# A change to a kernel

A Trainium2 kernel in Tile. Each change is traced through the code before it is run; then its result is given, and at the end why.

## The inputs

From the reference program:

~~~python
D_MODEL = 1024
BATCH = 1
SEQ = 256
DEPTH = 1
HEAD_DIM = 64
RWKV_HEADS = 8
RWKV_WIDTH = RWKV_HEADS * HEAD_DIM
MOBA_HEADS = 8
MOBA_WIDTH = MOBA_HEADS * HEAD_DIM
DECAY_LORA = 64
AAA_LORA = 64
GATE_LORA = 160
MOBA_BLOCK = 256
MOBA_TOPK = 3
Q_CHUNK = 64
ROT_DIM = HEAD_DIM // 4
ROPE_THETA = 500000.0
D_FF = 2816
CONV_WIDTH = 3
NORM_EPS = 1e-6
GN_EPS = 64e-5
N_BRANCH = 2
RWKV_IN = 3 * RWKV_WIDTH + DECAY_LORA + AAA_LORA + GATE_LORA
MOBA_IN = 3 * MOBA_WIDTH
GATE_IN = N_BRANCH * D_MODEL
IN_COLS = RWKV_IN + MOBA_IN + GATE_IN
kernel_name = 'hybrid_rwkv7_moba_convffn_block'
_drawn_inputs = setup_inputs
def setup_inputs(seed: int = 0) -> dict:
    key = jax.random.key(seed)
    ks = iter(jax.random.split(key, 32))
    L = DEPTH
    f32 = jnp.float32
    def nrm(shape, scale):
        return jax.random.normal(next(ks), shape, f32) * scale
    def unif(shape, lo, hi):
        return jax.random.uniform(next(ks), shape, f32, lo, hi)
    x = nrm((BATCH, SEQ, D_MODEL), 1.0)
    positions = jnp.broadcast_to(jnp.arange(SEQ, dtype=jnp.int32), (BATCH, SEQ))
    return {
        'x': x,
        'positions': positions,
        'norm1_g': 1.0 + nrm((L, D_MODEL), 0.02),
        'w_in': nrm((L, D_MODEL, IN_COLS), D_MODEL ** -0.5),
        'rwkv_mu': unif((L, RWKV_IN), 0.0, 1.0),
        'w_decay_up': nrm((L, DECAY_LORA, RWKV_WIDTH), 0.5 * DECAY_LORA ** -0.5),
        'decay_bias': unif((L, RWKV_WIDTH), -6.5, -1.5),
        'w_aaa_up': nrm((L, AAA_LORA, RWKV_WIDTH), 0.5 * AAA_LORA ** -0.5),
        'aaa_bias': nrm((L, RWKV_WIDTH), 0.1),
        'w_gate_up': nrm((L, GATE_LORA, RWKV_WIDTH), GATE_LORA ** -0.5),
        'rwkv_k_k': 0.85 + nrm((L, RWKV_WIDTH), 0.05),
        'rwkv_k_a': 1.0 + nrm((L, RWKV_WIDTH), 0.05),
        'rwkv_r_k': nrm((L, RWKV_HEADS, HEAD_DIM), 0.1),
        'rwkv_ln_g': 1.0 + nrm((L, RWKV_WIDTH), 0.02),
        'rwkv_ln_b': nrm((L, RWKV_WIDTH), 0.02),
        'q_norm_g': 1.0 + nrm((L, HEAD_DIM), 0.02),
        'k_norm_g': 1.0 + nrm((L, HEAD_DIM), 0.02),
        'w_branch_a': nrm((L, RWKV_WIDTH, D_MODEL), RWKV_WIDTH ** -0.5),
        'w_branch_b': nrm((L, MOBA_WIDTH, D_MODEL), MOBA_WIDTH ** -0.5),
        'w_out': nrm((L, D_MODEL, D_MODEL), D_MODEL ** -0.5),
        'norm2_g': 1.0 + nrm((L, D_MODEL), 0.02),
        'w_ffn_up': nrm((L, D_MODEL, 2 * D_FF), D_MODEL ** -0.5),
        'ffn_conv_w': nrm((L, CONV_WIDTH, D_FF), CONV_WIDTH ** -0.5),
        'ffn_conv_b': nrm((L, D_FF), 0.02),
        'w_ffn_down': nrm((L, D_FF, D_MODEL), D_FF ** -0.5),
    }
def setup_inputs(seed=0):
    import zlib
    import numpy as np
    out = dict(_drawn_inputs(seed))
    spreads = {}
    factors = {'norm1_g': 3.945,
     'w_decay_up': 8.0,
     'aaa_bias': 4.131,
     'rwkv_k_k': 30.566,
     'rwkv_k_a': 2.938,
     'rwkv_ln_g': 60.685,
     'rwkv_ln_b': 57.073,
     'q_norm_g': 29.251,
     'k_norm_g': 28.695,
     'norm2_g': 11.317,
     'ffn_conv_b': 16.134}
    for name, (base, spread) in spreads.items():
        noise = np.random.default_rng([zlib.crc32(name.encode()), seed]).standard_normal(out[name].shape)
        drawn = base * np.exp(spread * noise) if base else spread * noise
        out[name] = jnp.asarray(drawn.astype(out[name].dtype))
    for name, factor in factors.items():
        out[name] = (out[name] * factor).astype(out[name].dtype)
    return out
~~~

## The kernel

This version passes the check below. Parts that the changes do not touch are left out, as marked.

~~~python
import math
from contextlib import ExitStack
import numpy as np
import concourse.bass as bass
import concourse.tile as tile
from concourse import mybir
F32 = mybir.dt.float32
F32R = mybir.dt.float32r
I32 = mybir.dt.int32
AF = mybir.ActivationFunctionType
OP = mybir.AluOpType
AX = mybir.AxisListType
PSUM = bass.MemoryType.PSUM
DRAM = bass.MemoryType.DRAM
S = 256
D = 1024
H = 8
N = 64
CW = 512
DFF = 2816
RWKV_IN = 1824
MOBA0 = RWKV_IN
GATE0 = RWKV_IN + 3 * CW
ROT = 16
HALF = 8
NORM_EPS = 1e-6
GN_EPS = 64e-5
SLACK = {"chain": 1.7, "att": 1.4, "lv1": 2.5, "gn": 2.0}
DEC = math.exp(-0.5)
NEG = -3.0e38
def body(tc, x, positions, norm1_g, w_in, rwkv_mu, w_decay_up, decay_bias, w_aaa_up,
# ... lines 32 to 36 left out
    with ctx:
        cst = ctx.enter_context(tc.tile_pool(name="cst", bufs=1))
        wp = ctx.enter_context(tc.tile_pool(name="wp", bufs=1))
        sb = ctx.enter_context(tc.tile_pool(name="sb", bufs=1))
        ps = ctx.enter_context(tc.tile_pool(name="ps", bufs=1, space=PSUM))
        dr = ctx.enter_context(tc.tile_pool(name="dr", bufs=1, space=DRAM))
        joined = [False]
        NB4, NRAW, NHI, NLO = 10, 4, 4, 3
        def b8(name, shape):
            return sb.tile(shape, F32, name=name, tag="b8", bufs=5)
        def b4(name, shape=(128, 4, 256), dt=F32):
            return sb.tile(list(shape), dt, name=name, tag="b4", bufs=NB4)
        def by(name, shape=(128, 4, 256), dt=F32):
            return cst.tile(list(shape), dt, name=name, tag="by", bufs=4)
        def t1(name, shape=(128, 256), dt=F32):
            return sb.tile(list(shape), dt, name=name, tag="c1", bufs=8)
        def b2(name, shape, dt=F32):
            return sb.tile(shape, dt, name=name, tag="b2", bufs=9)
        def acc(name="acc"):
            return ps.tile([128, 512], F32, name=name, tag="acc", bufs=3)
        def chp(name="ch"):
            return ps.tile([128, 512], F32, name=name, tag="ch", bufs=3)
        def atp(name="at"):
            return ps.tile([128, 512], F32, name=name, tag="at", bufs=2)
        xr = x.rearrange("b s d -> (b s) d")
        def load_x(eng):
            xs = []
            for t in range(2):
                xt = b4("x").rearrange("p a b -> p (a b)")
                for cs in (slice(0, 512), slice(512, 1024)):
                    eng[t].dma_start(xt[:, cs], xr[t * 128:(t + 1) * 128, cs])
                xs.append(xt)
            return xs
        def rows(ap, n):
            return ap.rearrange("o d -> (o d)").rearrange("(n c) -> n c", c=128)
        p0 = t1("p0", (8, 128))
        p1 = t1("p1", (43, 128))
        p2 = t1("p2", (96, 128))
        mu1 = rwkv_mu[0]
        rk1 = r_k[0].rearrange("h n -> (h n)").rearrange("(n c) -> n c", c=128)
        x_sb = load_x((nc.sync, nc.sync))
        nc.scalar.dma_start(p0, rows(norm1_g, 8))
        first_low = []
        AR = b8("AR", [128, 16, 2, 64])
        ones = cst.tile([128, 512], mybir.dt.bfloat16, name="ones")
        jp = t1("jp", (128, 128), I32)
        jl = t1("jl", (128, 2, 64), I32)
        ident = cst.tile([128, 128], F32, name="ident")
        eps1 = cst.tile([128, 2], F32, name="eps1")
        warm = cst.tile([128, 1], F32, name="warm")
        gmask = cst.tile([128, 128], F32, name="gmask")
        bones = cst.tile([128, 128], F32, name="bones")
        rowf = cst.tile([128, 1], F32, name="rowf")
        cmask = cst.tile([128, 128], F32, name="cmask")
        rst = cst.tile([128, 4 * S], mybir.dt.bfloat16, name="rst")
        def late_consts():
            pool.memset(rst, 1.0)
            pool.memset(rst.rearrange("p (c i) -> p c i", i=64)[:, :, 0:1], 0.0)
            pool.memset(wgu[0:96, 1], 0.0)
            pool.memset(bones, 0.0)
            for q in range(2):
                pool.memset(bones[64 * q:64 * q + 64, 64 * q:64 * q + 64], 1.0)
            pool.tensor_scalar(gmask[:, 0:64], jl[:, 0], 0.0, None, op0=OP.is_gt)
            pool.tensor_scalar(gmask[:, 64:128], jl[:, 1], 0.0, None, op0=OP.is_ge)
            pool.tensor_scalar(cmask, jp, 0.0, NEG, op0=OP.is_gt, op1=OP.mult)
        def masks():
            dve.tensor_reduce(rowf, ident.rearrange("p (a b c) -> p a b c", a=4, b=2)[:, :, 1, :],
                              axis=AX.XY, op=OP.add)
        par = cst.tile([128, 51], F32, name="par")
        cpar = cst.tile([128, 96], F32, name="cpar")
        G1, MU, DB, AB, KK_, KA, RK, LG, LB = 0, 8, 23, 27, 31, 35, 39, 43, 47
        omm = cst.tile([128, 15], F32, name="omm")
        omka = cst.tile([128, 4], F32, name="omka")
        pts = []
        def params_turned():
            pe.transpose(pts[0][:, 0:43], p1, ident[:43, :43])
        def late_params():
            pt = pts[0]
            dve.tensor_copy(par[:, 8:51], pt[:, 0:43])
            dve.tensor_scalar(omm, par[:, MU:MU + 15], -1.0, 1.0, op0=OP.mult, op1=OP.add)
            dve.tensor_scalar(omka, par[:, KA:KA + 4], -1.0, 1.0, op0=OP.mult, op1=OP.add)
        def mlp_params():
            pt = atp("pt")
            pe.transpose(pt[:, 0:96], p2, ident[:96, :96])
            dve.tensor_copy(cpar, pt[:, 0:96])
        def col(i):
            return par[:, i:i + 1]
        wdu = cst.tile([128, CW], F32, name="wdu")
        wgu = cst.tile([128, 2, CW], F32, name="wgu")
        gqk = cst.tile([128, 2, 64], F32, name="gqk")
        posi = sb.tile([128, 2], I32, name="posi")
        loads, at_ = [], 0
        for r, n in ((mu1[0:1792].rearrange("(n c) -> n c", c=128), 14),
                     (mu1[1696:1824].rearrange("(n c) -> n c", c=128), 1),
                     (rows(decay_bias, 4), 4), (rows(aaa_bias, 4), 4), (rows(k_k, 4), 4), (rows(k_a, 4), 4),
                     (rk1, 4), (rows(ln_g, 4), 4), (rows(ln_b, 4), 4)):
            loads.append((p1[at_:at_ + n], r))
            at_ += n
        loads += [(wdu[0:64], w_decay_up[0]), (wdu[64:128], w_aaa_up[0]),
                  (wgu[:, 0], w_gate_up[0, 0:128]), (wgu[96:128, 1], w_gate_up[0, 128:160])]
        for i, g in enumerate((q_norm_g, k_norm_g)):
            loads.append((gqk[:, i], bass.AP(tensor=g.tensor, offset=g.offset, ap=[[0, 128], [1, 64]])))
        loads.append((posi, positions[0].rearrange("(t p) -> p t", p=128)))
        loads += [(p2[0:66], conv_w[0].rearrange("w (n c) -> (w n) c", c=128)), (p2[66:88], rows(conv_b, 22)),
                  (p2[88:96], rows(norm2_g, 8))]
        def small_loads(n):
            for _ in range(n):
                nc.gpsimd.dma_start(*loads.pop(0))
        last_exp, last_tanh = [], []
        trig = cst.tile([128, 2, 2, HALF], F32, name="trig")
        def rope_tables():
            ang = sb.tile([128, 2, 2, HALF], F32, name="ang")
            posf = sb.tile([128, 2], F32, name="posf")
            dve.tensor_copy(posf, posi)
            inv = sb.tile([128, HALF], F32, name="inv")
# ... lines 152 to 156 left out
            turns = sb.tile([128, 2, 2, HALF], F32, name="turns")
            MAGIC = 12582912.0
# ... lines 159 to 168 left out
            dve.tensor_scalar(ang[:, 1], ang[:, 1], math.pi / 2, None, op0=OP.add)
            dve.tensor_scalar(ang, ang, 3.1415925, -3.1415925, op0=OP.min, op1=OP.max)
            with tc.issue_after(last_exp[-1]):
                act.activation(trig, ang, AF.Sin)
        queue, raws, halves, ready = [], [], [], []
        skipped = [0]
        def load_next(first=False, early=False):
            if skipped[0]:
                skipped[0] -= 1
            elif queue:
                ap = queue.pop(0)
                k, c = ap.shape[1], ap.shape[2]
                raw = b4("raw", (128, 1024)) if early else wp.tile([128, 1024], F32, name="raw", tag="raw", bufs=NRAW)
                rv = raw[:, :k * c].rearrange("p (k c) -> p k c", k=k)
                for ks in ((slice(0, 2), slice(2, 4)) if first else (slice(0, k),)):
                    nc.sync.dma_start(rv[:, ks], ap[:, ks])
                raws.append((raw, k, c))
        nhi = [0]
        def split_hi():
            if raws:
                nhi[0] += 1
                eng = act
                raw, k, c = raws.pop(0)
                hi = wp.tile([128, 1024], F32R, name="whi", tag="whi", bufs=NHI)
                if eng is act:
                    act.copy(hi[:, :k * c], raw[:, :k * c])
                else:
                    eng.tensor_copy(hi[:, :k * c], raw[:, :k * c])
                halves.append((raw, hi, k, c))
        def split_lo(eng=dve):
            if halves:
                raw, hi, k, c = halves.pop(0)
                n = k * c
                lo = wp.tile([128, 1024], F32R, name="wlo", tag="wlo", bufs=NLO)
                eng.tensor_tensor(lo[:, :n], raw[:, :n], hi[:, :n].bitcast(F32), op=OP.subtract)
                ready.append((hi[:, :n].rearrange("p (k c) -> p k c", k=k),
                              lo[:, :n].rearrange("p (k c) -> p k c", k=k)))
                load_next()
        def weights(n=1):
            w = ready.pop(0)
            for _ in range(n):
                split_lo()
                split_hi()
            return w
        win = w_in[0].rearrange("(k p) c -> p k c", p=128)
        def run(gen):
            for _ in gen:
                pass
        def wst(o, n, xh, xl):
            nk, k0 = xh.shape[1], 0
            while k0 < nk:
                wh, wl = weights()
                kb = wh.shape[1]
                for m in range(n):
                    om, ms = o[:, m * 256:m * 256 + 256], slice(m * 128, m * 128 + 128)
                    for k in range(kb):
                        pe.matmul(om, wh[:, k, ms], xh[:, k0 + k], start=k0 + k + m == 0, stop=False,
                                  skip_group_check=True)
                        pe.matmul(om, wh[:, k, ms], xl[:, k0 + k], start=False, stop=False,
                                  skip_group_check=True)
                    for k in range(kb):
                        pe.matmul(om, wl[:, k, ms], xh[:, k0 + k], start=False,
                                  stop=k0 + k == nk - 1 and m == n - 1, skip_group_check=True)
                    yield 0.33 * kb, 0
                k0 += kb
        def xst(ps_, xh, xl, ahead=False):
            nk, k0 = xh.shape[1], 0
            kb = 1024 // ps_[0].shape[1]
            while k0 < nk:
                wh, wl = weights({nk - 2 * kb: 2, nk - kb: 0}.get(k0, 1) if ahead else 1)
                kb = wh.shape[1]
                for t in range(2):
                    ts = slice(t * 128, t * 128 + 128)
                    for k in range(kb):
                        K = k0 + k
                        pe.matmul(ps_[t], xh[:, K, ts], wh[:, k], start=K == 0, stop=False)
                        pe.matmul(ps_[t], xl[:, K, ts], wh[:, k], start=False, stop=False)
                    for k in range(kb):
                        K = k0 + k
# ... lines 248 to 254 left out
        def kh(ap, c0, n):
            kb = 1024 // n
            return [ap[:, k:k + kb, c0:c0 + n] for k in range(0, ap.shape[1], kb)]
# ... lines 258 to 267 left out
        WCUT = (0, 512, 1024)
# ... lines 269 to 275 left out
        hx = cst.tile([128, 8, 2, S], F32R, name="hx", tag="hx")
        hh, hl = hx[:, :, 0], hx[:, :, 1]
        def shift(dst, p, i):
            act.activation(dst, p, AF.Copy, scale=omm[:, i:i + 1])
            dve.scalar_tensor_tensor(dst[:, 1:S], p[:, 0:S - 1], col(MU + i), dst[:, 1:S],
                                     op0=OP.mult, op1=OP.add)
        def first_steps():
# ... lines 283 to 294 left out
            def keep_warm(n):
                for _ in range(n):
                    pe.matmul(p, ones[:, 0:128], ones, start=True, stop=True)
            keep_warm(8)
            pool.iota(jp, pattern=[[1, 128]], base=0, channel_multiplier=-1)
# ... lines 300 to 303 left out
            nc.gpsimd.dma_start(*loads.pop(4))
            act.activation(warm, eps1[:, 0:1], AF.Sqrt)
            ss = sb.tile([128, 2, 2], F32, name="ss1")
            rs = sb.tile([128, 2], F32, name="rs1")
            bk = [b("xt") for b in (chp, chp, chp, atp, atp, acc, acc)]
            def at(k):
                return bk[min(k, 6)][:, 0 if k < 7 else 256:256 if k < 7 else 512]
            for t in range(2):
                xn = [b2("xn1", [128, 512]) for _ in range(2)]
                for hf in range(2):
                    act.activation(xn[hf], x_sb[t][:, hf * 512:hf * 512 + 512], AF.Square,
                                   accum_out=ss[:, t, hf:hf + 1])
                    if hf == 0:
                        dve.tensor_scalar(ss[:, t, 0:1], ss[:, t, 0:1], 1.0 / D, NORM_EPS,
                                          op0=OP.mult, op1=OP.add)
                act.activation(rs[:, t:t + 1], ss[:, t, 1:2], AF.Sqrt, scale=1.0 / D, bias=ss[:, t, 0:1])
                dve.reciprocal(rs[:, t:t + 1], rs[:, t:t + 1])
                for hf in range(2):
                    src = x_sb[t][:, hf * 512:hf * 512 + 512]
                    if t and hf:
                        act.activation(xn[hf], src, AF.Copy, scale=rs[:, t:t + 1])
                    else:
                        for cs in ((slice(0, 256), slice(256, 512)) if t else (slice(0, 512),)):
                            dve.tensor_scalar(xn[hf][:, cs], src[:, cs], rs[:, t:t + 1], None, op0=OP.mult)
                if t == 0:
# ... lines 329 to 337 left out
            def high(k):
                if k in (1, 3):
                    dve.tensor_scalar(hh[:, k], at(k), col(G1 + k), None, op0=OP.mult)
                else:
                    act.activation(hh[:, k], at(k), AF.Copy, scale=col(G1 + k))
            def low(k):
                first_low.append(dve.scalar_tensor_tensor(hl[:, k], at(k), col(G1 + k), hh[:, k].bitcast(F32),
                                                          op0=OP.mult, op1=OP.subtract).ins)
            w = []
            for b in range(2):
                raw, k, c = raws.pop(0)
                hi = wp.tile([128, 1024], F32R, name="whi", tag="whi", bufs=NHI)
                lo = wp.tile([128, 1024], F32R, name="wlo", tag="wlo", bufs=NLO)
                w.append((raw, hi, lo))
            raw, hi, lo = w[0]
            for cs in (slice(0, 512), slice(512, 1024)):
                pool.tensor_copy(hi[:, cs], raw[:, cs])
            for k in range(8):
                high(k)
            for cs in (slice(0, 512), slice(512, 1024)):
                pool.tensor_tensor(lo[:, cs], raw[:, cs], hi[:, cs].bitcast(F32), op=OP.subtract)
            act.copy(w[1][1], w[1][0])
# ... lines 360 to 362 left out
            def first(b, lo_, xx, ks=(0, 1, 2, 3)):
                wv = w[b][lo_ + 1].rearrange("p (k c) -> p k c", k=4)
                for k in ks:
                    for m in range(2):
                        pe.matmul(p[:, m * 256:m * 256 + 256], wv[:, k, m * 128:m * 128 + 128], xx[:, 4 * b + k],
                                  start=lo_ + b + k + m == 0 and xx is hh, stop=lo_ + b + k + m == 6,
                                  skip_group_check=True)
            pts.append(atp("pt"))
            first(0, 0, hh)
            first(0, 1, hh, (0, 1))
# ... lines 373 to 383 left out
            late_consts()
            xwa = t1("xwa")
            xg = b2("xg", [128, 2, S])
            shift(xwa, p[:, 0:256], 12)
# ... lines 388 to 392 left out
        E = mybir.EngineType
        with tc.manual_schedule(engines={E.PE, E.Activation, E.DVE, E.Pool}):
            xwa, xg = first_steps()
        def proj2():
            p = acc()
            yield from wst(p, 2, hh, hl)
            return p
        def now(gen):
            while True:
                try:
                    next(gen)
                except StopIteration as e:
                    return e.value
        p = acc()
        run(wst(p, 1, hh, hl))
        shift(xg[:, 1], p[:, 0:256], 14)
        def flat(t):
            return t.rearrange("p a b -> p (a b)")
        def ch16(t):
            return t.rearrange("p a (c i) -> p (a c) i", i=64)
        def ch4(t):
            return t.rearrange("p a (c i) -> p a c i", i=64)
        def bsl(q):
            return slice(64 * (1 - q), 64 * (1 - q) + 64)
        def half(q):
            return slice(64 * q, 64 * q + 64)
        zs = {}
        done = {}
        yah = []
        PAR = ((0, half(0)), (1, half(1)))
        QA = ((0, 0), (1, 1), (0, 1), (1, 0))
        def gslot(ct, c=0):
            return 8 * (ct % 2) + 4 * (ct // 2) + c
        def proj4(nm, i0):
            z = b4("z" + nm)
            for j in range(2):
                p = yield from proj2()
                for i in range(2):
                    shift(z[:, 2 * j + i], p[:, i * 256:(i + 1) * 256], i0 + 2 * j + i)
            zs[nm] = z
        def need(nm, d):
            while nm not in d:
                yield 0, 0.5
        def chain():
            sg, av, kp = b4("sg"), b4("av"), b4("kp")
            pw = [[(chp if j else atp)() for _ in range(2)] for j in range(2)]
            for ct in range(4):
                for n, lo_ in enumerate((0, 64)):
                    pe.matmul(pw[ct // 2][n][:, ct % 2 * 256:ct % 2 * 256 + 256],
                              wdu[lo_:lo_ + 64, ct * 128:(ct + 1) * 128],
                              xwa[lo_:lo_ + 64], start=True, stop=True)
            for ct in range(4):
                for n, (dst, bi) in enumerate(((sg, DB), (av, AB))):
                    act.activation(dst[:, ct], pw[ct // 2][n][:, ct % 2 * 256:ct % 2 * 256 + 256], AF.Sigmoid,
                                   bias=col(bi + ct))
            yield 2.2, 3.0
            act.activation(xg[:, 0], xg[:, 0], AF.Sigmoid)
            act.activation(xg[:, 1], xg[:, 1], AF.Sigmoid)
            L = by("L")
            dve.tensor_tensor_scan(flat(L), rst, flat(sg), 0.0, op0=OP.mult, op1=OP.add)
            e2, e3 = sg, L
            act.activation(flat(e2), flat(L), AF.Exp, scale=-DEC)
            last_exp.append(act.activation(flat(e3), flat(L), AF.Exp, scale=DEC).ins)
            for ct in range(4):
                act.activation(kp[:, ct], av[:, ct], AF.Identity, scale=col(KA + ct),
                               bias=omka[:, ct:ct + 1])
            PC = cst.tile([128, 4, 4], F32, name="PC")
            dve.tensor_copy(PC, ch4(e2)[:, :, :, 63])
            yield 0.1, 6.0
            yield from need("k", zs)
            zk = zs["k"]
            sq = by("sq")
            for ct in range(4):
                act.activation(sq[:, ct], zk[:, ct], AF.Square, scale=col(KK_ + ct))
            yield 0, 4.5
            kk = sq
            for j in range(2):
                p = chp("pss")
                for a in range(2):
                    pe.matmul(p[:, a * 256:a * 256 + 256], bones, sq[:, 2 * j + a], start=True, stop=True)
                kj = flat(kk[:, 2 * j:2 * j + 2])
                dve.tensor_scalar(kj, p, 1e-24, None, op0=OP.max)
                last_exp.append(act.activation(kj, kj, AF.Sqrt).ins)
                dve.reciprocal(kj, kj)
            yield 0.9, 3.0
            dve.tensor_tensor(flat(kp), flat(kp), flat(zk), op=OP.mult)
            for ct in range(4):
                dve.scalar_tensor_tensor(kk[:, ct], zk[:, ct], col(KK_ + ct), kk[:, ct],
                                         op0=OP.mult, op1=OP.mult)
            KB = cst.tile([128, 2112], F32, name="KB", tag="KB")
            def kbv(q, a):
                return KB[:, 64 * q:64 * q + 2048].rearrange("p (u a i) -> p u a i", a=2, i=64)[:, :, a]
            def kb(q, u):
                return KB[half(q), 128 * u + 64 * q:128 * u + 64 * q + 128]
            dve.scalar_tensor_tensor(AR[:, :, 0, 1:64], ch16(kk)[:, :, 1:64], -1.0,
                                     ch16(e2)[:, :, 0:63], op0=OP.mult, op1=OP.mult)
            act.activation(AR[:, :, 0, 0], ch16(kk)[:, :, 0], AF.Copy, scale=-1.0)
            yield 0, 2.0
            bb = av
            dve.tensor_tensor(flat(bb), flat(kk), flat(av), op=OP.mult)
            yield 0, 1.0
            pool.tensor_tensor(kbv(0, 1), ch16(bb), ch16(e3), op=OP.mult)
            for q, hs in PAR:
                dve.tensor_tensor(kbv(q, q)[hs], ch16(kp)[hs], ch16(e3)[hs], op=OP.mult)
                yield 0, 1.0
            yield from need("r", zs)
            zr = zs["r"]
            dve.tensor_tensor(AR[:, :, 1], ch16(zr), ch16(e2), op=OP.mult)
            yield 0, 1.0
            G = [b8(f"G{q}", [128, 16, 128]) for q in range(2)]
            d1 = dr.tile([128, 256], F32, name="d1")
            d2 = dr.tile([128, 256], F32, name="d2")
            d3 = dr.tile([8, 2, 8, 256], F32, name="d3")
            Tb = sb.tile([128, 16, 16], F32, name="Tb")
            def banks(nm):
                return [[(chp if j else atp)(nm) for _ in range(2)] for j in range(2)]
            yield 0, 4.0
            KBt = [b2("KBt", [128, 4, 128]) for _ in range(3)]
            pk = [[p.rearrange("p (c a i) -> p c a i", c=2, a=4) for p in pj] for pj in banks("pk")]
            for c in range(3):
                for ct in range(4):
                    for q, hs in PAR:
                        pe.transpose(pk[c // 2][q][:, c % 2, ct], kb(q, 4 * ct + c), ident[hs, hs])
            for c in range(3):
                for q, hs in PAR:
                    act.copy(KBt[c][:, :, hs], pk[c // 2][q][:, c % 2])
            yield 1.4, 4.0
            with tc.issue_after(first_low[-1]):
                masks()
            for g in range(2):
                pg = [[p.rearrange("p (u i) -> p u i", u=4) for p in pj] for pj in banks("pgr")]
                for ct in (2 * g, 2 * g + 1):
                    for c in range(4):
                        u = 4 * ct + c
                        for q, hs in PAR:
                            pe.matmul(pg[ct % 2][q][:, c], kb(q, u), AR[hs, u].rearrange("p a i -> p (a i)"),
                                      start=True, stop=True)
                for ct in (2 * g, 2 * g + 1):
                    for q in range(2):
                        dve.tensor_tensor(G[q][:, gslot(ct):gslot(ct) + 4], pg[ct % 2][q],
                                          gmask[:, None, :].to_broadcast([128, 4, 128]), op=OP.mult)
                yield 2.1, (5.0, 0.1)[g]
            both = (nc.gpsimd, nc.sync)
            hp = ExitStack()
            hp.enter_context(tc.high_priority())
            for q, hs in PAR:
                for b in range(4):
                    q0 = bsl(q).start + 16 * b
                    r0 = (q * 4 + b) * 16
                    both[b % 2].dma_start(d1[r0:r0 + 16].rearrange("u (j i) -> j u i", j=16),
                                          G[q][q0:q0 + 16, :, 16 * b:16 * b + 16])
                nc.gpsimd.dma_start(Tb[hs], d1[hs].rearrange("u (j i) -> u j i", j=16))
            Xb = b2("Xb", [128, 2, 16, 16])
            dve.memset(Xb[:, 0], 0.0)
            dve.memset(Xb[:, 0].rearrange("p i n -> p (i n)")[:, 0:256:17], 1.0)
            tmp = b2("tmp", [128, 512])
            mid_ = sb.tile([128, 64], F32, name="mid")
            def sub(t, r, c, n, w):
                f = t.rearrange("p i n -> p (i n)")
                o = 16 * r + c
                return bass.AP(tensor=f.tensor, offset=f.offset + o * f.ap[-1][0],
                               ap=[f.ap[0], [68, n], [1, w]])
            def diag(t, r, c, nr, nc_):
                f = t.rearrange("p i n -> p (i n)")
                return bass.AP(tensor=f.tensor, offset=f.offset + 16 * r + c,
                               ap=[f.ap[0], [68, 4], [16, nr], [1, nc_]])
            def spread(v, ax, n):
                d = list(v.shape)
                return (v[:, :, :, None] if ax == 3 else v[:, :, None, :]).to_broadcast(
                    d[:2] + ([d[2], n] if ax == 3 else [n, d[2]]))
            X_ = Xb[:, 0]
            dve.tensor_copy(diag(X_, 1, 0, 3, 1)[:, :, :, 0], sub(Tb, 0, 1, 4, 3))
            for j in (1, 2):
                ni, nn = 3 - j, j + 1
# ... lines 567 to 571 left out
            for w, at_ in ((4, (0, 8)), (8, (0,))):
# ... lines 573 to 575 left out
                for a_, o in enumerate(at_):
                    dve.tensor_tensor(tv[:, a_],
                                      Tb[:, o:o + w, o + w:o + 2 * w].rearrange("p k i -> p i k")[:, :, None, :]
                                      .to_broadcast([128, w, w, w]),
                                      X_[:, o:o + w, o:o + w].rearrange("p k n -> p n k")[:, None, :, :]
                                      .to_broadcast([128, w, w, w]), op=OP.mult)
                dve.tensor_reduce(mv.rearrange("p a i n -> p (a i n)"),
                                  tv.rearrange("p a i n k -> p (a i n) k"), axis=AX.X, op=OP.add)
                for a_, o in enumerate(at_):
                    dve.tensor_tensor(tv[:, a_],
                                      X_[:, o + w:o + 2 * w, o + w:o + 2 * w][:, :, None, :]
                                      .to_broadcast([128, w, w, w]),
                                      mv[:, a_].rearrange("p k n -> p n k")[:, None, :, :]
                                      .to_broadcast([128, w, w, w]), op=OP.mult)
                for a_, o in enumerate(at_):
                    dve.tensor_reduce(X_[:, o + w:o + 2 * w, o:o + w], tv[:, a_], axis=AX.X, op=OP.add)
# ... lines 592 to 597 left out
            X = b4("X", (128, 16, 64))
# ... lines 599 to 615 left out
            VU = b8("VU", [128, 4, 2, 4, 64])
            for j in range(2):
                pv = chp("pv").rearrange("p (a q n) -> p a q n", a=4, q=2)
                for ct in range(4):
                    pe.transpose(pv[:, ct].rearrange("p q n -> p (q n)"), zv[:, ct, j * 128:j * 128 + 128], ident)
# ... lines 621 to 624 left out
            Z0 = b4("Z0", (128, 2, 4, 2, 64))
            pz = [chp("pz0").rearrange("p (c j n) -> p c j n", c=4, j=2) for _ in range(2)]
            for c in range(4):
                for j in range(2):
                    for q, a in QA:
                        ct = 2 * j + a
                        pe.matmul(pz[q][bsl(a), c, j], G[q][half(q), gslot(ct, c), 0:64],
                                  VU[half(q), c, q, ct], start=True, stop=True)
            for q in range(2):
                act.copy(Z0[:, q], pz[q])
            yield 1.4, 3.0
            bp = zr
            for ct in range(4):
                dve.scalar_tensor_tensor(bp[:, ct], zr[:, ct], col(RK + ct), kp[:, ct],
                                         op0=OP.mult, op1=OP.mult)
            bon = zr
            A1 = b4("A1")
            for j in range(2):
                p, pg = (chp(), chp("pg")) if j else (atp(), atp("pg"))
                for i in range(2):
                    ct = 2 * j + i
                    cs, os = slice(ct * 128, ct * 128 + 128), slice(i * 256, i * 256 + 256)
                    pe.matmul(p[:, os], bones, bp[:, ct], start=True, stop=True)
                    pe.matmul(pg[:, os], wgu[:, 0, cs], xg[:, 0], start=True, stop=False)
                    pe.matmul(pg[:, os], wgu[:, 1, cs], xg[:, 1], start=False, stop=True)
                yield 2.7, 0.2
                dve.tensor_tensor(bon[:, 2 * j:2 * j + 2].rearrange("p a b -> p (a b)"), p,
                                  zv[:, 2 * j:2 * j + 2].rearrange("p a b -> p (a b)"), op=OP.mult)
                for i in range(2):
                    ct = 2 * j + i
                    pgi = pg[:, i * 256:i * 256 + 256]
                    act.activation(A1[:, ct], pgi, AF.Copy, scale=col(LG + ct))
                    dve.scalar_tensor_tensor(bon[:, ct], bon[:, ct], col(LB + ct), pgi,
                                             op0=OP.add, op1=OP.mult)
            A2 = bon
            def quad(side, h):
                return slice(64 * side + 32 * h, 64 * side + 32 * h + 32)
            def two_banks(nm, n):
                return [chp(nm)[:, 0:8 * n].rearrange("p (u n) -> p u n", n=n) for _ in range(2)]
            yield 0, 4.5
            pp = two_banks("pp", 32)
            for h in range(2):
                for i in range(8):
                    for q, a in QA:
                        u = 8 * a + i
                        pe.matmul(pp[q][quad(1 - a, h), i], G[q][quad(1 - q, h), u, 32 * h:32 * h + 32],
                                  X0[quad(1 - q, h), u], start=True, stop=True)
                if h == 0:
                    yield 0.6, 2.5
            P = b2("P", [128, 2, 8, 32])
            with tc.high_priority():
                act.copy(P[:, 0], pp[0])
                dve.tensor_copy(P[:, 1], pp[1])
            yield 0.6, 2.5
            px = two_banks("px", 16)
            for i in range(8):
                for q, a in QA:
                    s_ = quad(1 - a, 0)
                    pe.matmul(px[a][quad(1 - q, 0), i], X[s_, 8 * q + i, 0:32], P[s_, q, i, 0:16],
                              start=True, stop=True)
            for a in range(2):
                for q in range(2):
                    v = X0[quad(1 - q, 0), 8 * a:8 * a + 8, 0:16]
                    with tc.high_priority():
                        dve.scalar_tensor_tensor(v, px[a][quad(1 - q, 0)], rowf[quad(1 - q, 0)], v,
                                                 op0=OP.mult, op1=OP.add)
            yield 0.6, 2.5
            pt = chp("pxt")[:, 0:256].rearrange("p (u n) -> p u n", n=16)
            for h in range(2):
                for u in range(16):
                    for a in range(2):
                        s_ = quad(1 - a, h)
                        pe.matmul(pt[s_.start:s_.start + 16, u], P[s_, u // 8, u % 8, 0:16],
                                  X[s_, u, 32 * h + 16:32 * h + 32], start=True, stop=True)
                if h == 0:
                    yield 0.6, 2.5
            for h in range(2):
                for a in range(2):
                    r0 = quad(a, h).start
                    with tc.high_priority():
                        act.copy(X[r0:r0 + 16, :, 32 * h + 16:32 * h + 32], pt[r0:r0 + 16])
            yield 0.6, 2.5
            pp = two_banks("pp", 32)
            for i in range(8):
                for q, a in QA:
                    u = 8 * a + i
                    pe.matmul(pp[q][quad(1 - a, 1), i], G[q][quad(1 - q, 0), u, 32:64],
                              X0[quad(1 - q, 0), u], start=True, stop=True)
            P = b2("P", [128, 2, 8, 32])
            with tc.high_priority():
                for q in range(2):
                    act.copy(P[quad(0, 1), q], pp[q][quad(0, 1)])
                    dve.tensor_copy(P[quad(1, 1), q], pp[q][quad(1, 1)])
            yield 0.6, 3.0
            pt = chp("pxt").rearrange("p (u n) -> p u n", n=32)
            for u in range(16):
                for a in range(2):
                    pe.matmul(pt[quad(1 - a, 0), u], P[quad(1 - a, 1), u // 8, u % 8],
                              X[quad(1 - a, 1), u, 32:64], start=True, stop=True)
            with tc.high_priority():
                act.copy(X[quad(0, 0), :, 32:64], pt[quad(0, 0)])
                dve.tensor_copy(X[quad(1, 0), :, 32:64], pt[quad(1, 0)])
# ... lines 727 to 730 left out
            def group_norm():
                for c in range(4):
                    yield from need(c, ny)
                    y = ny[c]
                    cs = slice(64 * c, 64 * c + 64)
                    st = sb.tile([128, 3, 4], F32, name="st", tag="st", bufs=2)
                    dve.tensor_reduce(st[:, 0], y, axis=AX.X, op=OP.add)
                    dve.tensor_scalar(st[:, 0], st[:, 0], -1.0 / N, None, op0=OP.mult)
                    yc, sq2 = t1("yc", (128, 4, 64)), t1("sq2", (128, 4, 64))
                    dve.tensor_tensor(yc, y, st[:, 0][:, :, None].to_broadcast([128, 4, 64]), op=OP.add)
                    act.activation(sq2, yc, AF.Square)
                    yield 0, 0.8
                    dve.tensor_reduce(st[:, 1], sq2, axis=AX.X, op=OP.add)
                    dve.tensor_scalar(st[:, 1], st[:, 1], 1.0 / N, GN_EPS, op0=OP.mult, op1=OP.add)
                    pool.tensor_tensor(st[:, 2], st[:, 1], eps1[:, 1:2].to_broadcast([128, 4]), op=OP.pow)
                    dve.tensor_tensor(yc, yc, st[:, 2][:, :, None].to_broadcast([128, 4, 64]), op=OP.mult)
                    yield 0, 3.0 if c < 3 else 4.0
                    while not joined[0] and "chain" not in done:
                        yield 0, 0.1
                    p = chp("pc").rearrange("p (a n) -> p a n", a=8)
                    for j in range(2):
                        pe.transpose(p[:, 2 * j:2 * j + 2].rearrange("p a n -> p (a n)"),
                                     yc[:, 2 * j:2 * j + 2].rearrange("p q n -> p (q n)"), ident)
                    yf = t1("yf", (128, 4, 64))
                    dve.tensor_tensor(yf, p[:, 0:4], A1[:, :, cs], op=OP.mult)
                    dve.tensor_tensor(yf, yf, A2[:, :, cs], op=OP.add)
# ... lines 757 to 759 left out
            threads.insert(1, ["gn", group_norm(), 0.0])
            joined[0] = True
            St = None
            for c in range(4):
                def two(nm):
                    return [chp(nm).rearrange("p (a n) -> p a n", a=8) for _ in range(2)]
                if St is not None:
                    pz = two("pz")
                    for j in range(2):
                        for q, a in QA:
                            ct = 2 * j + a
                            pe.matmul(pz[q][bsl(a), j], AR[half(q), 4 * ct + c, 0], St[half(q), ct],
                                      start=True, stop=True)
                    with tc.high_priority():
                        for q in range(2):
                            dve.tensor_tensor(Z0[:, q, c], pz[q][:, 0:2], Z0[:, q, c], op=OP.add)
                    yield 0.5, 2.3
                pu = two("pu")
                for j in range(2):
                    for q, a in QA:
                        pe.matmul(pu[a][bsl(q), j], X[bsl(a), 8 * q + 4 * j + c], Z0[bsl(a), q, c, j],
                                  start=True, stop=True)
                with tc.high_priority():
                    for a in range(2):
                        act.copy(VU[bsl(0), c, 0, a:4:2], pu[a][bsl(0), 0:2])
                        dve.tensor_copy(VU[bsl(1), c, 1, a:4:2], pu[a][bsl(1), 0:2])
                yield 0.6, 2.3
                if c < 3:
                    pS = chp("pS").rearrange("p (a n) -> p a n", a=8)
                    for h in range(8):
                        ct, q = divmod(h, 2)
                        pe.matmul(pS[half(q), ct], KBt[c][:, ct, half(q)], VU[:, c, q, ct],
                                  start=True, stop=True)
                    Sn = t1("Sn", (128, 4, 64))
                    pcb = PC[:, :, c][:, :, None].to_broadcast([128, 4, 64])
                    with tc.high_priority():
                        if St is None:
                            dve.tensor_tensor(Sn, pS[:, 0:4], pcb, op=OP.mult)
# ... lines 798 to 801 left out
                if St is not None:
                    for j in range(2):
                        for q, a in QA:
                            ct = 2 * j + a
                            pe.matmul(py[q][half(a), j], AR[half(q), 4 * ct + c, 1], St[half(q), ct],
                                      start=j == 0, stop=False, skip_group_check=True)
                for j in range(2):
                    for q, a in QA:
# ... lines 810 to 820 left out
        def finish_qk(p, i, t):
# ... lines 822 to 827 left out
            r2 = sb.tile([128, 8], F32, name="r2", tag="r2", bufs=2)
# ... lines 829 to 834 left out
            ro = sb.tile([128, 4, 8, HALF], F32, name="ro", tag="ro", bufs=2)
# ... lines 836 to 844 left out
        def flat3(t):
            return t.rearrange("p h n -> p (h n)")
        def attention():
# ... lines 848 to 862 left out
            sc1 = cst.tile([128, 2112], F32, name="sc1", tag="KB")[:, 0:2048].rearrange("p (h k) -> p h k", k=256)
# ... lines 864 to 877 left out
            def softmax(t, j, nh, sc):
                nk = 128 * (t + 1)
                mx = sb.tile([128, nh], F32, name="mx", tag="mx", bufs=2)
                dve.tensor_reduce(mx, sc, axis=AX.X, op=OP.max)
                dve.tensor_scalar(mx, mx, -0.125, None, op0=OP.mult)
                sm = sb.tile([128, nh], F32, name="sm", tag="sm", bufs=2)
                for h in range(nh):
                    act.activation(sc[:, h], sc[:, h], AF.Exp, scale=0.125, bias=mx[:, h:h + 1],
                                   accum_out=sm[:, h:h + 1])
                dve.reciprocal(sm, sm)
                dve.tensor_tensor(sc, sc, sm[:, :, None].to_broadcast([128, nh, nk]), op=OP.mult)
            def turned_w(t, j, nh, sc):
                pTs = []
                for g in range(2):
                    pp = atp("ppt")
                    pT = b2("pT", [128, 512])
                    for i in range(4):
                        h, b = g * nh // 2 + i // (t + 1), i % (t + 1)
                        pe.transpose(pp[:, i * 128:i * 128 + 128], sc[:, h, b * 128:b * 128 + 128], ident)
                    act.copy(pT, pp)
                    pTs.append(pT)
                return pTs
            def weighted(t, pTs):
                po = atp("po").rearrange("p (i c) -> p i c", i=4)
                for ct in range(4):
                    for b in range(t + 1):
                        for q, hs in PAR:
                            n = (2 * ct + q) * (t + 1) + b
                            pe.matmul(po[hs, ct], qkv[2][:, b, 2 * ct + q],
                                      pTs[n // 4][:, n % 4 * 128:n % 4 * 128 + 128],
                                      start=ct + b == 0, stop=ct == 3 and b == t, skip_group_check=True)
                hv = ybh[:, :, t * 128:t * 128 + 128]
                act.copy(hv, po)
                dve.tensor_tensor(ybl[:, :, t * 128:t * 128 + 128], po, hv.bitcast(F32), op=OP.subtract)
# ... lines 912 to 929 left out
        def gates(br, j):
            if j % 2 == 0:
                gt2 = b4("gt", (128, 2, 512))
                gts[br][j:j + 2] = gt2[:, 0], gt2[:, 1]
            p = yield from proj2()
            last_tanh[:] = [act.activation(gts[br][j], p, AF.Tanh, scale=0.5).ins]
# ... lines 936 to 954 left out
            def attention_input(i):
                qkv.append(b4("qkv", (128, 2, 8, 64)))
                ps_ = [acc(), acc()]
                yield from xst(ps_, hh, hl)
                for t in range(2):
                    finish_qk(ps_[t], i, t)
# ... lines 961 to 997 left out
        mhl += [sb.tile([128, 8, S], F32R, name=n, tag="b8", bufs=5) for n in ("mh", "ml")]
        run(branch(0, *yah))
        mh, ml = mhl
        hx = cst.tile([128, 8, 2, S], F32R, name="hx", tag="hx")
        hh, hl = hx[:, :, 0], hx[:, :, 1]
        ss = sb.tile([128, 2, 2], F32, name="ss2")
        rs = sb.tile([128, 2], F32, name="rs2")
        rsb = t1("rsb")
        def turned(k0, k1):
            for k in range(k0, k1, 2):
                p = (chp if k < 6 else atp)("xt").rearrange("p (k t c) -> p k t c", k=2, t=2)
                for t in range(2):
                    for i in range(2):
                        pe.transpose(p[:, i, t], x_sb[t][:, (k + i) * 128:(k + i) * 128 + 128], ident)
                for i in range(2):
                    pk = p[:, i].rearrange("p t c -> p (t c)")
                    a = act.activation(hh[:, k + i], pk, AF.Copy, scale=cpar[:, 88 + k + i:89 + k + i]).ins
                    d = dve.scalar_tensor_tensor(hl[:, k + i], pk, cpar[:, 88 + k + i:89 + k + i], hh[:, k + i].bitcast(F32),
                                                 op0=OP.mult, op1=OP.subtract).ins
            return a, d
# ... lines 1018 to 1028 left out
        def token_scale():
            rx = t1("rx2", (128, 2, 128))
            p = atp("prs")
            for t in range(2):
                dve.tensor_reduce(rs[:, t:t + 1], ss[:, t], axis=AX.X, op=OP.add)
            dve.tensor_scalar(rs, rs, 1.0 / D, NORM_EPS, op0=OP.mult, op1=OP.add)
            pool.tensor_tensor(rs, rs, eps1[:, 1:2].to_broadcast([128, 2]), op=OP.pow)
            dve.tensor_copy(rx, rs[:, :, None].to_broadcast([128, 2, 128]))
            for t in range(2):
                pe.transpose(p[:, t * 128:t * 128 + 128], rx[:, t], ident)
            act.copy(rsb, p[:, 0:S])
# ... lines 1040 to 1052 left out
        def summed(dst, p):
            dve.tensor_reduce(dst, p.rearrange("p (a s) -> p s a", a=2), axis=AX.X, op=OP.add)
# ... lines 1055 to 1114 left out
        of = out.rearrange("b s d -> (b s) d")
# ... lines 1116 to 1136 left out
_INS = ['x', 'positions', 'norm1_g', 'w_in', 'rwkv_mu', 'w_decay_up', 'decay_bias', 'w_aaa_up',
# ... lines 1138 to 1140 left out
def kernel(**inputs):
# ... lines 1142 to 1145 left out
    for name in _INS:
        a = np.ascontiguousarray(inputs[name])
        arrays[f"in_{name}_dram"] = a
        args.append(nc.dram_tensor(f"in_{name}_dram", a.shape, mybir.dt.from_np(a.dtype),
                                   kind="ExternalInput").ap())
    args.append(nc.dram_tensor("out_0_dram", (1, S, D), F32, kind="ExternalOutput").ap())
# ... lines 1152 to 1156 left out
~~~

## The check

Each version is built for the chip and then run in the instruction-level simulator with its race detector on. The run must end, and the outputs must be finite and agree with the reference within bounds. A version can fail by a data race, a semaphore race, a deadlock, NaN or inf, wrong values, a read of memory that it has not written, or a refusal by the build. The simulator fills memory that was never written with NaN and refuses most reads of bytes that still belong to an earlier tile. Tile gives a tile its slot at its first write; tiles of one tag take their slots in the order in which the code first writes them, while other ready work may be reordered; a deadlock over slots is found when the kernel is built.

## Change 1, to the kernel above

~~~diff
--- before.py
+++ after.py
@@ -88,6 +88,7 @@
         bones = cst.tile([128, 128], F32, name="bones")
         rowf = cst.tile([128, 1], F32, name="rowf")
         cmask = cst.tile([128, 128], F32, name="cmask")
+        spread16 = cst.tile([128, 128], F32, name="spread16")
         rst = cst.tile([128, 4 * S], mybir.dt.bfloat16, name="rst")
         def late_consts():
             pool.memset(rst, 1.0)
@@ -102,6 +103,8 @@
         def masks():
             dve.tensor_reduce(rowf, ident.rearrange("p (a b c) -> p a b c", a=4, b=2)[:, :, 1, :],
                               axis=AX.XY, op=OP.add)
+            dve.tensor_scalar(spread16[:, 0:64], rowf.to_broadcast([128, 64]), -0.0625, 0.0625, op0=OP.mult, op1=OP.add)
+            dve.tensor_scalar(spread16[:, 64:128], rowf.to_broadcast([128, 64]), 0.0625, None, op0=OP.mult)
         par = cst.tile([128, 51], F32, name="par")
         cpar = cst.tile([128, 96], F32, name="cpar")
         G1, MU, DB, AB, KK_, KA, RK, LG, LB = 0, 8, 23, 27, 31, 35, 39, 43, 47
@@ -458,6 +461,8 @@
                                bias=omka[:, ct:ct + 1])
             PC = cst.tile([128, 4, 4], F32, name="PC")
             dve.tensor_copy(PC, ch4(e2)[:, :, :, 63])
+            with tc.issue_after(last_exp[-1]):
+                masks()
             yield 0.1, 6.0
             yield from need("k", zs)
             zk = zs["k"]
@@ -465,20 +470,25 @@
             for ct in range(4):
                 act.activation(sq[:, ct], zk[:, ct], AF.Square, scale=col(KK_ + ct))
             yield 0, 4.5
+            p = chp("pss")
+            for ct in range(4):
+                pe.matmul(p[32 * ct:32 * ct + 32, 0:256], bones[:, 0:128:4], sq[:, ct], start=True, stop=True,
+                          skip_group_check=True)
+            rq = t1("rq")
+            dve.tensor_scalar(rq, p[:, 0:256], 1e-24, None, op0=OP.max)
+            last_exp.append(act.activation(rq, rq, AF.Sqrt).ins)
+            dve.reciprocal(rq, rq)
+            yield 0.5, 5.0
+            dve.tensor_tensor(flat(kp), flat(kp), flat(zk), op=OP.mult)
             kk = sq
-            for j in range(2):
-                p = chp("pss")
-                for a in range(2):
-                    pe.matmul(p[:, a * 256:a * 256 + 256], bones, sq[:, 2 * j + a], start=True, stop=True)
-                kj = flat(kk[:, 2 * j:2 * j + 2])
-                dve.tensor_scalar(kj, p, 1e-24, None, op0=OP.max)
-                last_exp.append(act.activation(kj, kj, AF.Sqrt).ins)
-                dve.reciprocal(kj, kj)
-            yield 0.9, 3.0
-            dve.tensor_tensor(flat(kp), flat(kp), flat(zk), op=OP.mult)
+            pr = [chp("prx").rearrange("p (a c) -> p a c", a=2) for _ in range(2)]
             for ct in range(4):
-                dve.scalar_tensor_tensor(kk[:, ct], zk[:, ct], col(KK_ + ct), kk[:, ct],
+                g = slice(32 * ct, 32 * ct + 32)
+                pe.matmul(pr[ct // 2][:, ct % 2], spread16[g], rq[g], start=True, stop=True)
+            for ct in range(4):
+                dve.scalar_tensor_tensor(kk[:, ct], zk[:, ct], col(KK_ + ct), pr[ct // 2][:, ct % 2],
                                          op0=OP.mult, op1=OP.mult)
+            yield 0.5, 0
             KB = cst.tile([128, 2112], F32, name="KB", tag="KB")
             def kbv(q, a):
                 return KB[:, 64 * q:64 * q + 2048].rearrange("p (u a i) -> p u a i", a=2, i=64)[:, :, a]
@@ -517,8 +527,6 @@
                 for q, hs in PAR:
                     act.copy(KBt[c][:, :, hs], pk[c // 2][q][:, c % 2])
             yield 1.4, 4.0
-            with tc.issue_after(first_low[-1]):
-                masks()
             for g in range(2):
                 pg = [[p.rearrange("p (u i) -> p u i", u=4) for p in pj] for pj in banks("pgr")]
                 for ct in (2 * g, 2 * g + 1):
~~~

### Trace

1. Hunks in order.
   - Hunk 1: adds `spread16`, [128,128] F32 in pool `cst`, 512 bytes per partition.
   - Hunk 2: `masks()` gains two DVE `tensor_scalar` writes of `spread16` from `rowf`.
   - Hunk 3: `masks()` is called after the write of `PC`, under `issue_after(last_exp[-1])`.
   - Hunk 4: one `chp("pss")` bank now takes four 32-partition outputs. `rq` takes a `c1` slot. Two `chp("prx")` banks take four matmuls from 32-partition slices of `spread16` and `rq`. `kk` is then formed from PSUM.
   - Hunk 5: the later `masks()` call goes.

2. Contents of `spread16`. `ident.rearrange(... a=4, b=2)[:, :, 1, :]` has c = 16, so it selects columns 16–31, 48–63, 80–95 and 112–127. `rowf[k]` is therefore 1 where k mod 32 ≥ 16, else 0. Columns 0:64 get -rowf/16 + 1/16: 1/16 for the lower 16 rows of a quadrant, 0 for the upper. Columns 64:128 get rowf/16, the opposite. All 128 columns are written.

3. Is the norm arithmetic right? `bones[:, 0:128:4]` has 32 columns: 0, 4, …, 60, then 64, …, 124. The first 16 lie in head 0's block, the other 16 in head 1's. At ct=0, rows 0–15 of `p` hold head 0's sum and rows 16–31 head 1's. At ct=2 the same fills rows 64–95, and at ct=3 rows 96–127. After `max`, `Sqrt` and `reciprocal`, `rq` holds the inverse norms. The second matmul at ct=0 gives, for output row m < 64, sixteen terms of r0/16, which is r0; for m ≥ 64 it gives r1. So `pr[ct // 2][:, ct % 2]` equals the old broadcast reciprocal, and the values close.

4. Could moving `masks()` make it read `ident` unwritten, or leave `rowf` late? `ident` already serves `pe.transpose(pts[0][:, 0:43], p1, ident[:43, :43])`, and an earlier read of it only waits under Tile's tracked dependency. Its defining lines are among those left out of first_steps. `rowf` is read later, in the `px` correction. `last_exp[-1]` is an ACT instruction while `masks()` traces only DVE ones, so that `issue_after` adds no edge and no cycle. The dropped edge to `first_low[-1]` was a DVE ordering edge only; the data waits remain.

5. Are the new operands legal? `rowf.to_broadcast([128, 64])` is a step-0 SBUF read, similar in form to `eps1[:, 1:2].to_broadcast([128, 4])`. The `kk` instruction has one PSUM tensor, `pr`, and one SBUF tensor, `zk`, so it keeps to one PSUM tensor input. The stationary step of 4 lies in the free dimension. Output starts of 0/32/64/96 are column tile positions; starts of 0/32/64/96 for `spread16[g]` and `rq[g]` are row tile positions, equal on both operands.

6. The first four matmuls share bank `p`. Do they collide or clear one another? Each uses all 128 contraction rows and writes its own quadrant: 0–31, 32–63, 64–95, 96–127. The zero region of a starting matmul is bank × quadrant, so none clears another's bits. Column tiles may share a bank on disjoint partitions. DVE's read of `p` follows by Tile's dependency. This place is clean.

7. Slots. `ch` has three: `p` and two `pr` are exactly three, and `p` is released after the `tensor_scalar` into `rq`. The `kk` instructions release `pr` before `banks("pk")`. `c1` has eight slots. Of the earlier tiles, `p2` can stay long, while `jp`, `jl`, `p0`, `p1` and `xwa` have readers already traced ahead. No circular wait appears.

8. Space, per partition.
   - `b8` 40960, `b4` 40960, `by` 16384, `c1` 8192, `b2` 18432, weight tags 45056, `hx` 16384, `KB` 8448: 194816.
   - Printed constants, padded to 32 bytes: 12768, giving 207584.
   - `Tb`, `mid`, `ro`, `ang`, `turns`: 3584, giving 211168. Small statistics tiles: about 544, giving 211712.
   - With 512 more: 212224, against about 212800 (about 208 KiB). The printed sum fits by about 600 bytes. Tiles in left-out lines cannot be counted, so no refusal can be claimed.

9. The `pr` matmuls: which banks and row tiles meet? Each `chp` tile is 512 fp32, 2048 bytes, one bank; the view with a=2 makes halves of 256 columns within that bank.
   - ct=0: rows 0–31, bank `pr[0]`, columns 0–255, output partitions 0–127.
   - ct=1: rows 32–63, bank `pr[0]`, columns 256–511, partitions 0–127.
   - ct=2: rows 64–95, bank `pr[1]`, columns 0–255.
   - ct=3: rows 96–127, bank `pr[1]`, columns 256–511.

   So ct=0 and ct=1 are different row tiles of one tiling mode, writing the same bank and the same four quadrants. The pair ct=2, 3 repeats this.

10. Does anything order ct=0 before ct=1? Both depend only on `spread16`, `rq` and the bank slot, with no instruction reading between them. Tile gives two TensorE instructions in one bank queue order only. The Trainium skill's TensorE page says matmuls in different row groups run concurrently, starting about 4 ns apart: in-order start and end do not stop the overlap. With 256 columns each, the two overlap almost fully. Its PSUM page says different row tiles cannot access one bank at the same time, that software must synchronise them, and that two such writes into one bank × quadrant raise the collision error. Disjoint columns do not help, since the unit is bank × quadrant.

11. Is that pattern already in the passing code, which would show it tolerated? `pw[ct // 2][n]` gives row half n its own bank. `pk` and `pg` index the bank by `q`, the row half. `pz[q]` reads `half(q)`, `pu[a]` reads `bsl(a)`, `px[a]` reads `quad(1 - a, 0)`. In `pp[q][quad(1 - a, h), i]` the two h row tiles share a bank but write different quadrants, as do those of `pxt`. The printed code therefore keeps row tiles apart by bank or quadrant; the new loop is the one printed place that does not.

12. Wrong start flags at `pr`? ct=1's start clears the bits of ct=0's columns, but nothing accumulates there, so the values would stand without the collision.

13. Weighing: arithmetic, operands, moved masks and slots close; space is tight but not shown to overflow. The row-tile conflict in `pr[0]`, repeated in `pr[1]`, is unordered on any schedule that issues the pair together, and the pair becomes ready together. The forecast is that the race detector reports a PSUM bank conflict between the `prx` matmuls of ct=0 and ct=1.

Verdict before the run: it fails with a data race (chance of passing: 12 in 100).

### Result

The version failed with a data race.

~~~text
PsumBankConflict: PSUM bank conflict (core 0): PE WRITE(prx_699) and the earlier PE WRITE(prx_699) both use PSUM bank 3, partitions 0-31, and nothing orders them: the earlier instruction is PE instruction #331 and engine PE is only synchronized with PE instructions through #300. PSUM collision: two Tensor Engine matmuls from different row tiles (stationary operands at SBUF partitions 0 and 32, tiling mode 32x128) write the same PSUM bank quadrant (partitions 0-127 and 0-127) without ordering. The PE array runs different row tiles of one tiling mode concurrently; on trn2 this is NRT error 1004 (PSUM_COLLISION) at 4 or more fp32 columns per matmul and silently wrong sums at 1-2 columns.
Prior Instruction I-701 :  PE Matmult wait:S[DVE_49]>=77 out=[dt.float32@prx_699_set:[[512, 128], [1, 256]]] in=[dt.float32@rq_607_set:[[256, 32], [1, 256]], dt.float32@spread16_90_set:[[128, 32], [1, 128]]] start_tensor_calc=True stop_tensor_calc=True tile_size=(32, 128) tile_position=(0, 0) 
Current Instruction I-702 :  PE Matmult out=[dt.float32@prx_699_set+256:[[512, 128], [1, 256]]] in=[dt.float32@rq_607_set+8192:[[256, 32], [1, 256]], dt.float32@spread16_90_set+4096:[[128, 32], [1, 128]]] start_tensor_calc=True stop_tensor_calc=True tile_size=(32, 128) tile_position=(32, 0)  update:S[PE_49]+=8
~~~

## Trying a fix

Steps 9 and 10 found this fault. I-701 and I-702 are the ct=0 and ct=1 matmuls, from SBUF partitions 0 and 32, both in prx_699, bank 3. Each of the four row tiles gets a bank of its own; the pair in `pr[1]` has the same slip and is mended too.

~~~diff
--- before.py
+++ after.py
@@ -482,10 +482,10 @@
             dve.tensor_tensor(flat(kp), flat(kp), flat(zk), op=OP.mult)
             kk = sq
-            pr = [chp("prx").rearrange("p (a c) -> p a c", a=2) for _ in range(2)]
+            pr = [(chp if ct % 2 else atp)("prx")[:, 0:256] for ct in range(4)]
             for ct in range(4):
                 g = slice(32 * ct, 32 * ct + 32)
-                pe.matmul(pr[ct // 2][:, ct % 2], spread16[g], rq[g], start=True, stop=True)
+                pe.matmul(pr[ct], spread16[g], rq[g], start=True, stop=True)
             for ct in range(4):
-                dve.scalar_tensor_tensor(kk[:, ct], zk[:, ct], col(KK_ + ct), pr[ct // 2][:, ct % 2],
+                dve.scalar_tensor_tensor(kk[:, ct], zk[:, ct], col(KK_ + ct), pr[ct],
                                          op0=OP.mult, op1=OP.mult)
             yield 0.5, 0
~~~

Each row tile now writes its own live PSUM tile, so no two share a bank, and the values stay the same. PSUM still has eight banks. The group takes two `ch` and two `at` slots, the same mix as `banks("pk")`, and its readers follow without a yield. The remaining risk is another thread holding `at` slots at this point, or a later fault that the first stop hid. Both look small. Chance of passing: 85 in 100.

The patched version passed the check.

The run confirms that the build, the race detector and the values accept the version with four `prx` banks; the patched version was not run on a chip. The patch cures the fault, since each row tile now writes its own bank. It keeps `spread16`, `rq` and the moved `masks()`, and gives up two `at` slots while `pr` is live. The hunk for `pr` serves both pairs, so no run tested either pair alone. The printed code shows no other place to mend.

## Why change 1 failed

The deciding rule is on the Trainium skill's PSUM page: two row tiles of one tiling mode may not write one bank × quadrant at the same time, and queue order does not prevent it.

Before the change, `bones` and `sq` gave each norm matmul all 128 contraction rows, so two of them could share a `pss` bank without being different row tiles.

A chip would be harmed: the PSUM page reports error 1004, and each `prx` matmul is well past the width at which it was measured. This kernel on a chip is not run.

The trace in hindsight. The right cause was reached before the run. Steps 9 and 10 decided it and hold. The message names the pair in `pr[0]`; the pair ct=2 and 3 in `pr[1]` has the same shape but is not named, and the patched version separates it too.

Step 8 left the space open, over printed tiles; the build reached simulation, which settles that doubt. The patched version keeps `spread16`, `rq` and the moved `masks()` and passes, so the doubts of steps 2 to 7 close for the simulator.

To carry over. When a change makes matmuls contract over fewer than 128 partitions, from different start partitions such as 0 and 64 or 0, 32, 64 and 96, write down the bank and output quadrants of each row tile; two row tiles of one tiling mode with only queue order between them may not write one bank × quadrant, even at disjoint columns.
